# A change to a kernel

A Trainium2 kernel in raw Bass. Each change is traced through the code before it is run; then its result is given, and at the end why.

## The inputs

From the reference program:

~~~python
D_MODEL = 1024
BATCH = 1
SEQ = 512
DEPTH = 2
DEC_BATCH = 8
DEC_SEQ = 1
PAST_LEN = 2048
PAGE_SIZE = 128
EPS = 1e-6
N_SUB = 3
MACARON_W = 0.5
D_FF = 2816
HG_HEADS = 8
HG_KEY = 128
HG_VAL = 128
HG_WIDTH = HG_HEADS * HG_VAL
HG_CHUNK = 64
SSM_HEADS = 16
SSM_HEAD_DIM = 64
SSM_INNER = SSM_HEADS * SSM_HEAD_DIM
SSM_GROUPS = 4
SSM_STATE = 128
SSM_CONV = 4
SSM_CONV_CH = SSM_INNER + 2 * SSM_GROUPS * SSM_STATE
SSM_CHUNK = 64
AB_SIZES = (HG_HEADS * HG_KEY, HG_HEADS * HG_KEY, HG_WIDTH, HG_WIDTH, SSM_INNER, SSM_CONV_CH, SSM_HEADS)
AB_IN = sum(AB_SIZES)
AB_OUT = HG_WIDTH + SSM_INNER
MLA_HEADS = 16
MLA_Q_RANK = 512
MLA_KV_RANK = 256
MLA_NOPE = 128
MLA_ROPE = 64
MLA_V = 128
MLA_SCALE = (MLA_NOPE + MLA_ROPE) ** -0.5
ROPE_THETA = 10000.0
Q_BLOCK = 128
kernel_name = "hgrn2_ssd_mla_macaron_adaln_step"
F32 = jnp.float32
~~~

The reference program's inputs, by name, type and shape:

~~~text
x_prompt: float32 [1, 512, 1024]
x_sample: float32 [8, 1, 1024]
c_prompt: float32 [1, 1024]
c_sample: float32 [8, 1024]
state_hgrn: float32 [8, 8, 128, 128]
state_ssm: float32 [8, 16, 128, 64]
state_conv: float32 [8, 3, 2048]
cache_ckv: float32 [160, 128, 256]
cache_kpe: float32 [160, 128, 64]
page_table: int32 [8, 16]
ada_w: float32 [2, 1024, 9216]
ada_b: float32 [2, 9216]
norm_pre: float32 [2, 3, 1024]
norm_post: float32 [2, 3, 1024]
ffn_wg: float32 [2, 2, 1024, 2816]
ffn_wu: float32 [2, 2, 1024, 2816]
ffn_wd: float32 [2, 2, 2816, 1024]
w_in_ab: float32 [1024, 7184]
w_out_ab: float32 [2048, 1024]
hg_lb_logits: float32 [3, 1024]
hg_norm: float32 [1024]
ssm_conv_w: float32 [4, 2048]
ssm_conv_b: float32 [2048]
ssm_dt_bias: float32 [16]
ssm_a_log: float32 [16]
ssm_d: float32 [16]
ssm_norm: float32 [1024]
mla_w_dq: float32 [1024, 512]
mla_g_q: float32 [512]
mla_w_uq: float32 [512, 3072]
mla_w_dkv: float32 [1024, 320]
mla_g_kv: float32 [256]
mla_w_uk: float32 [256, 16, 128]
mla_w_uv: float32 [256, 16, 128]
mla_w_o: float32 [2048, 1024]
~~~

## The kernel

This version passes the check below. Parts that the changes do not touch are left out, as marked.

~~~python
from contextlib import ExitStack
import numpy as np
import concourse.bass as bass
from concourse import mybir
F32 = mybir.dt.float32
F32R = mybir.dt.float32r
BF16 = mybir.dt.bfloat16
I32 = mybir.dt.int32
ALU = mybir.AluOpType
ACT = mybir.ActivationFunctionType
AX_X = mybir.AxisListType.X
P = 128
D = 1024
DC = D // P
NP_ = 512
NB = 8
# ... lines 17 to 28 left out
HD = 64
MH = 16
RC = 2
ROPE = 64
PAGE = 128
NPAGE = 16
PAST = PAGE * NPAGE
QR_ = 32
QUARTERS = P // QR_
# ... lines 38 to 40 left out
PAGE_W = 4 * PAGE + 64
SCALE = float((128 + 64) ** -0.5)
NEG = -1e30
# ... lines 44 to 54 left out
def constants():
# ... lines 56 to 72 left out
    half = ROPE // 2
# ... lines 74 to 82 left out
    own = np.full((QR_, NB, NB), NEG)
# ... lines 84 to 120 left out
def build_program(nc, A, O):
    ctx = ExitStack()
    with ctx:
        def sb(name, shape, dt=F32):
# ... lines 125 to 131 left out
        def sem(name):
            return ctx.enter_context(nc.semaphore(name))
        PS = ctx.enter_context(nc.psum_tensor("PS", [P, 8, 512], F32))
# ... lines 135 to 140 left out
        Y, (HH,) = shared("sub_out", DC * T, [("hid_hi", [P, DC, T], F32R)])
        H, Y = (t[:, :].rearrange("p (a b) -> p a b", a=DC) for t in (H, Y))
# ... lines 143 to 147 left out
        W, (_, E0L, E1B, _, E1H) = shared(
            "weight_ring", 2 * WS * P,
            [("ring0", [P, 2 * DC * P], F32), ("early0_rest", [P, DC * P], BF16), ("early1_bf", [P, DC * P], BF16),
             ("ring1", [P, 2 * DC * P], F32), ("early1_hi", [P, DC * P], F32R)])
# ... lines 152 to 166 left out
        BIG, (GH_, GB, GL, MST), (_, OCH, OCB), (_, MIX_IN, _, GHB, GHL, GWL) = shared(
            "arena", 23600,
            [("gu_hi", [P, FC, T], F32R), ("gu_bf", [P, FC, T], BF16), ("gu_rest", [P, FC, T], BF16),
             ("mod_space", [P, 3 * P + 2 * DC * NSEQ], F32)],
            [("heads", [P, 2 * DC, T], F32), ("heads_hi", [P, 2 * DC, T], F32R), ("heads_bf", [P, 2 * DC, T], BF16)],
            [("hgrn_heads", [P, DC, T], F32), ("mixer_in", [P, DC, T], F32),
# ... lines 173 to 176 left out
        def const(name, rows=P):
# ... lines 178 to 182 left out
        class Arena:
            def __init__(self, t, start=0):
                self.t, self.at = t, start
            def take(self, *shape, rows=P):
                n = int(np.prod(shape))
                ap = self.t[0:rows, self.at:self.at + n]
                self.at += n
                assert self.at <= self.t.shape[1], self.at
                if len(shape) == 1:
                    return ap
                names = "abcd"[:len(shape)]
                return ap.rearrange(f"p ({' '.join(names)}) -> p {' '.join(names)}",
                                    **{k: v for k, v in zip(names, shape)})
        NORMED = Arena(BIG).take(DC, T)
        ar = Arena(MST)
# ... lines 198 to 200 left out
        ar = Arena(BIG)
        OC = ar.take(16, T)
# ... lines 203 to 223 left out
        yar = Arena(Y.rearrange("p a b -> p (a b)"))
# ... lines 225 to 231 left out
        ar = Arena(BIG, mix0)
# ... lines 233 to 267 left out
        assert ar.at <= HGRN_END
        SEG = EV[:, :, 0:NP_]
        yar = Arena(Y.rearrange("p a b -> p (a b)"))
        SM0 = yar.take(NB, GH, HD)
        CEX = yar.take(GH, NP_)
        SUU = CEX.rearrange("p a b -> p (a b)")[:, 0:2 * T].rearrange("p (a b) -> p a b", a=2)
        EAA = const("spare")[:, 0:16 * NB]
        ar = Arena(BIG, mix0)
        GQ = ar.take(4)
        GKV = ar.take(RC)
        CKV = ar.take(RC, T)
        KPE = ar.take(T)
        QL = ar.take(RC, MH, NB)
        QPS = ar.take(MH, NB, rows=ROPE)
        OL = ar.take(RC, MH, NB)
        CKVS = ar.take(RC, P, rows=NB)
        mla0 = ar.at
        CQ = Y[:, 0:4, :]
        CQH, CQB, CQL = HH[:, 4:8, :], GHB[:, 0:4, :], GHL[:, 0:4, :]
        QPE = H
        TMP = ar.take(T)
# ... lines 289 to 295 stand in the diff
        SMX = ar.take(2, 4)
        SNB = ar.take(2, 4)
        SRS = ar.take(2, 4)
# ... lines 299 to 302 left out
        def weights_of(qb):
            start = qb * (qb + 1) // 2 * P
            return PR[:, start:start + (qb + 1) * P]
        QLB = ar.take(RC, QR_)
        QPB = ar.take(2, QR_)
        PTD = ar.take(4, P)
        PTO = ar.take(QR_, rows=NB)
        DST = ar.take(10)
        ROW = ar.take(QR_ + P, rows=1)
        PD = ar.take(4, PAGE)
        PDO = ar.take(NB, rows=QR_)
        OP = ar.take(RC * P)
        WF = W[:, :, :].rearrange("p a b -> p (a b)")
        HEAD_W = 8 * P
        MLA_CONST = _COLS["neg"][1]
        war = Arena(WF, 2 * HEAD_W)
        yar = Arena(Y.rearrange("p a b -> p (a b)"))
# ... lines 320 to 329 stand in the diff
        const_in = sem("const_in")
        wait_passed = sem("wait_passed")
        w_arrived = [sem("w_arrived0"), sem("w_arrived1")]
# ... lines 333 to 439 left out
        m_cks = sem("m_cks")
        p_qc = sem("p_qc")
        p_perm = sem("p_perm")
# ... lines 443 to 452 stand in the diff
        p_pn = sem("p_pn")
        p_pt = sem("p_pt")
        p_ptc = sem("p_ptc")
        p_o = sem("p_o")
# ... lines 457 to 465 stand in the diff
        p_kv = sem("p_kv")
        p_kvc = sem("p_kvc")
        b_bc = sem("b_bc")
# ... lines 469 to 487 left out
        def pair(bank, cols=HT, rows=P):
# ... lines 489 to 491 left out
        def apart(eng):
            eng.sem_inc(wait_passed, 1)
# ... lines 494 to 497 left out
        GROUPS = {}
# ... lines 499 to 570 left out
        def _(sp):
            sp.dma_start(CT[:, :], A["const"]).then_inc(const_in, 16)
            sp.dma_start(X[:, :, :], A["x"]).then_inc(const_in, 16)
            sp.dma_start(CR, A["c"]).then_inc(const_in, 16)
            sp.dma_start(ADB[:, :, :], A["ada_b"]).then_inc(const_in, 16)
            sp.dma_start(NPRE[:, :, :], A["norm_pre"]).then_inc(const_in, 16)
            sp.dma_start(NPOST[:, :, :], A["norm_post"]).then_inc(const_in, 16)
            sp.dma_start(TABLE[:, :], A["page_table"]).then_inc(const_in, 16)
            def load(base, i, jj, tiles, src):
                slot = (base + jj) % 2
                sp.wait_ge(w_free, i * 2 + (base + jj + 1))
                sp.dma_start(W[:, slot, 0:tiles * P], src).then_inc(w_arrived[slot], 16)
# ... lines 583 to 587 left out
            def down(s, src, tiles, first):
# ... lines 589 to 591 left out
                def ada(i, jj):
                    if s < 5:
                        sp.wait_ge(mod_sums, i * 2 + ((s + 1) * 8 + jj + 1))
                        sp.dma_start(AD[:, :], A["ada_w"][i * 2 + ((s + 1) * 8 + jj)]).then_inc(ada_arrived, 16)
                if s == 1:
                    weights(0, 0)
                    weights(0, 1)
                    sp.wait_ge(part_done, ssm_group(SG_ - 1, 5) + 3)
# ... lines 600 to 612 left out
            for layer in range(2):
                ffn_up(layer * 3, layer * 2)
                down(layer * 3, A["ffn_wd"], FC, layer * 2 * DC)
                if layer == 0:
                    with sp.Fori(0, HG) as h:
                        for jj in range(2):
                            load(LOADS["hgrn"], h, jj, 16, A["w_hgrn"][h * 2 + jj])
                    with sp.Fori(0, SG_) as g:
                        for jj in range(2):
                            load(LOADS["ssm"], g, jj, 24, A["w_ssm"][g * 2 + jj])
                    down(1, A["w_out_ab"], 16, 0)
                else:
                    base = LOADS["latent"]
                    load(base, 0, 0, 16, A["mla_dq"][0])
                    load(base, 0, 1, 16, A["mla_dq"][1])
                    load(base, 0, 2, 24, A["mla_dkv"])
                    with sp.Fori(0, MH // 4) as i:
                        for jj in range(2):
                            load(LOADS["pairs"], i, jj, 24, A["mla_pairs"][i * 2 + jj])
                    base = LOADS["heads"]
                    sp.wait_ge(w_free, base + 2)
                    def head_weights(i, jj):
                        slot = (base + jj) % 2
                        sp.wait_ge(w_free, i * 2 + (base + jj + 1))
                        sp.dma_start(WF[:, slot * HEAD_W:(slot + 1) * HEAD_W],
# ... lines 638 to 647 stand in the diff
                        for jj in range(2):
                            pages_of(i, jj)
                            head_weights(i, jj + 2)
                    for jj in range(2):
                        pages_of(NB // 2 - 1, jj)
                    sp.wait_ge(k_free[0], NB // 2 + 1)
                    sp.wait_ge(w_free, LOADS["uv"] + 2)
# ... lines 655 to 660 stand in the diff
        @block.gpsimd
        def _(pool):
            pool.sem_inc(s_stored, 1)
            pool.sem_inc(st_ok, 1)
            pool.sem_inc(cv_ok, 1)
            pool.wait_ge(part_done, after_down(0))
            pool.wait_ge(acc_ready, 2)
            pool.dma_start(LB, A["lb_logits"]).then_inc(vec_in, 16)
            pool.dma_start(HVEC[:, 2, :], A["hg_norm"]).then_inc(vec_in, 16)
            pool.dma_start(CT2[:, :], A["mixer_const"]).then_inc(vec_in, 16)
            pool.dma_start(MSK[:, :, :], A["masks"]).then_inc(vec_in, 16)
            with pool.Fori(0, HG) as h:
                pool.wait_ge(h_done, h + 1)
                apart(pool)
                pool.dma_start(S0, A["state_hgrn"][h]).then_inc(s_loaded, 16)
                pool.wait_ge(h_s, h + 1)
                apart(pool)
                pool.dma_start(O["hgrn_prompt"][h], ST[:, NCH - 1, :]).then_inc(out_stored, 16)
                pool.wait_ge(s_new, h + 1)
                apart(pool)
                pool.dma_start(O["hgrn_sample"][h], S0).then_inc(out_stored, 16)
                pool.wait_ge(out_stored, h * 32 + 32)
                pool.sem_inc(s_stored, 1)
            pool.wait_ge(stage_done, 3 * HGRN_DONE)
            for dst, name in ((CW, "conv_w"), (DSK, "ssm_d"), (SNW, "ssm_norm"), (DTW, "w_dt"), (SMS[:, 0:2], "ssm_small")):
                pool.dma_start(dst, A[name]).then_inc(g_in, 16)
            pool.dma_start(STC, A["state_conv"][0]).then_inc(st_cin, 16)
            for g in range(SG_):
                pool.wait_ge(g_done, g + 1)
                pool.dma_start(SM0, A["state_ssm"][g]).then_inc(st_in, 16)
# ... lines 691 to 696 left out
                pool.sem_inc(cv_ok, 1)
                pool.wait_ge(g_conv, g * 4 + 4)
                if g + 1 < SG_:
                    pool.dma_start(STC, A["state_conv"][g + 1]).then_inc(st_cin, 16)
# ... lines 701 to 705 left out
                pool.sem_inc(st_ok, 1)
            pool.wait_ge(part_done, after_down(3))
            pool.wait_ge(acc_ready, 8)
            pool.dma_start(GQ, A["mla_gq"]).then_inc(m_cks, 16)
            pool.dma_start(GKV, A["mla_gkv"]).then_inc(m_cks, 16)
            pool.dma_start(CT2[:, MLA_CONST:], A["mixer_const"][:, MLA_CONST:]).then_inc(m_cks, 16)
            pool.wait_ge(m_norm, 4)
            pool.dma_start(O["ckv"], CKV).then_inc(out_stored, 16)
            pool.dma_start(O["kpe"], KPE[0:ROPE, :]).then_inc(out_stored, 16)
# ... lines 715 to 721 left out
        def _(pe):
            fence = fencer(pe)
            pe.sem_inc(w_free, 2)
# ... lines 725 to 937 left out
            def hgrn():
# ... lines 939 to 941 left out
                def head(h, more):
# ... lines 943 to 1033 left out
            def ssm():
# ... lines 1035 to 1039 left out
                product(0, [DTW[:, k, :] for k in range(DC)], rows_of(MIX_IN, DC), rows=16).then_inc(d_pe, 1)
# ... lines 1041 to 1053 left out
                def group_of_heads(g, more):
# ... lines 1055 to 1099 left out
                    for j in range(GH):
                        lo = (j % 2) * HD
# ... lines 1102 to 1128 left out
            def mla():
# ... lines 1130 to 1154 left out
                for c in range(3):
                    pe.wait_ge(m_copy, c + 2)
                    product(2 * (c + 1), tiles(slot, c * DC, DC), rows_of(H, DC)).then_inc(m_proj, 1)
                    if c == 0:
                        pe.wait_ge(m_copy, 4)
                        product(0, [ONES] * 4, rows_of(Y[:, 4:8, :], 4)).then_inc(m_ss, 1)
# ... lines 1161 to 1167 left out
                def queries(i, jj):
# ... lines 1169 to 1182 left out
                    for hh in range(2):
                        for r in range(RC):
                            last = pe.matmul(PS[:, 1, 3 * P + (hh * 2 + r) * NB:3 * P + (hh * 2 + r + 1) * NB],
                                             ukt[:, hh, r * P:(r + 1) * P], OC[:, i * 4 + (jj * 2 + hh), NP_:T],
                                             start=True, stop=True)
                    last.then_inc(p_ql, 1)
                def key_piece(n, hh):
                    if hh == 0:
                        w_ready(pe, LOADS["heads"], 0, n)
                    pe.wait_ge(p_kvc, 4 * n + 2 * hh)
                    for k in range(RC):
                        first = (LOADS["heads"] + n) % 2 * HEAD_W + (hh * 2 + k) * P
                        last = pe.matmul(PS[:, 4, :], WF[:, first:first + P], CKV[:, k, 0:NP_],
                                         start=(k == 0), stop=(k == RC - 1))
                    last.then_inc(p_kv, 1)
                def value_piece(n, half):
# ... lines 1199 to 1204 stand in the diff
                                             CKV[:, k, c * CH:(c + 1) * CH], uv[:, k, :],
                                             start=(k == 0), stop=(k == RC - 1))
                    last.then_inc(p_kv, 1)
# ... lines 1208 to 1221 stand in the diff
                        for qb in range(kb, 4):
                            last = pe.transpose(PS[:, kb, (qb - kb) * P:(qb - kb + 1) * P],
                                                weights_of(qb)[:, kb * P:(kb + 1) * P], IDENT)
                    last.then_inc(p_pt, 1)
                def mixed(n, hh):
                    pe.wait_ge(p_kvc, 4 * n + 4)
                    pe.wait_ge(p_ptc, n * 2 + hh + 1)
                    for kb in range(4):
                        last = pe.matmul(PS[:, 0, kb * P:NP_], VT[n % 2][:, kb, hh, :], keys_of(kb),
                                         start=(kb == 0), stop=(kb == 3))
# ... lines 1232 to 1242 stand in the diff
                                              start=(part == 0), stop=False)
                                else:
                                    half = part - RC
                                    pe.matmul(out[:, half * 64:half * 64 + 64], QPB[:, half, :],
                                              page[:, 4 * PAGE:4 * PAGE + 64], start=False, stop=(half == 1))
                    own = PS[0:QR_, 7, 256:256 + NB]
                    for r in range(RC):
                        pe.matmul(own, QLB[:, r, :], CKV[:, r, NP_:T], start=(r == 0), stop=False)
                    pe.matmul(own, QPB[0:ROPE, 0, :], KPE[0:ROPE, NP_:T], start=False, stop=True).then_inc(b_sc, 1)
# ... lines 1252 to 1270 stand in the diff
                    pe.wait_ge(b_row, n + 1)
                    pe.matmul(PS[:, 7, 392:393], ROW[:, QR_:QR_ + P], ONES[0:1, 0:1], start=True, stop=True)                        .then_inc(b_bc, 1)
                    pe.wait_ge(b_ex, n + 1)
                    for j in range(4):
                        pe.transpose(PS[:, 5, j * P:(j + 1) * P], PD[:, j, :], IDENT)
                    pe.transpose(PS[0:NB, 6, 0:QR_], PDO, IDENT[0:QR_, 0:QR_]).then_inc(b_pt, 1)
# ... lines 1277 to 1283 left out
                    if more:
                        key_piece(n + 1, 1)
# ... lines 1286 to 1291 left out
                    for r in range(RC):
# ... lines 1293 to 1295 left out
                with pe.Fori(0, MH // 4) as i:
                    for jj in range(2):
                        queries(i, jj)
# ... lines 1299 to 1304 stand in the diff
                last.then_inc(m_perm, 1)
                keep_busy(2, 10)
                for half in range(2):
                    key_piece(0, half)
                    value_piece(0, half)
# ... lines 1310 to 1314 left out
                for hh in range(8):
                    for k in range(RC):
                        last = pe.matmul(PS[:, 0, hh * NB:(hh + 1) * NB], W[:, slot, (k * 8 + hh) * P:(k * 8 + hh + 1) * P],
                                         OL[:, k, hh, :], start=(k == 0), stop=(k == RC - 1))
                last.then_inc(u_o, 1)
                pe.wait_ge(u_o, 1)
                pe.sem_inc(w_free, 1)
                slot = w_ready(pe, LOADS["uv"], 0, 1)
                for hh in range(8):
                    for k in range(RC):
                        last = pe.matmul(PS[:, 1, hh * NB:(hh + 1) * NB], W[:, slot, (k * 8 + hh) * P:(k * 8 + hh + 1) * P],
                                         OL[:, k, 8 + hh, :], start=(k == 0), stop=(k == RC - 1))
                last.then_inc(u_o, 1)
                pe.wait_ge(u_o, 2)
                pe.sem_inc(w_free, 1)
# ... lines 1330 to 1346 left out
        def _(act):
# ... lines 1348 to 1359 left out
            def pre_squares(n, hf, chunks):
                for c in chunks:
                    if n:
                        act.wait_ge(x_ready, piece(n - 1, hf, c))
                    act.activation(Y[:, c, side(hf)], X[:, c, side(hf)], ACT.Square).then_inc(pre_sq, 1)
# ... lines 1365 to 1370 left out
            def normed(n, hf, c):
                cols = prompt_half(hf)
# ... lines 1373 to 1382 left out
                if n == 1:
                    act.drain()
                    act.activation(GHB[:, c, side(hf)], dst[:, c, side(hf)], ACT.Copy).then_inc(bf_ready, 1)
            def cut_parts(src, hi, bf):
                act.activation(hi, src, ACT.Copy).then_inc(w_hi_ready, 1)
                act.activation(bf, src, ACT.Copy).then_inc(w_bf_ready, 1)
# ... lines 1389 to 1458 left out
            def down(s):
                stage, mixer = ("down", s), s % 3 == 1
                base, loads, _ = GROUPS[stage]
# ... lines 1462 to 1504 left out
                if mixer:
                    for c in range(2 * DC):
                        if c % DC == 0:
                            cut(0, 0, c // DC)
                        if c % 2:
                            act.activation(OCH[:, c, :], OC[:, c, :], ACT.Copy).then_inc(oc_hi, 1)
                        act.activation(OCB[:, c, :], OC[:, c, :], ACT.Copy).then_inc(oc_bf, 1)
# ... lines 1512 to 1526 left out
            def hgrn():
# ... lines 1528 to 1548 left out
                def head(h, more):
# ... lines 1550 to 1561 left out
                    act.activation(two(VF), pair(6), ACT.Copy).then_inc(h_vf, 1)
# ... lines 1563 to 1565 left out
                    act.activation(VV.rearrange("p a b -> p (a b)"), PS[:, 6, :], ACT.Copy).then_inc(h_v, 1)
# ... lines 1567 to 1575 left out
                    act.activation(KDT.rearrange("p a b -> p (a b)"), PS[:, 4, :], ACT.Copy).then_inc(h_kdt, 1)
# ... lines 1577 to 1593 left out
            def ssm():
# ... lines 1595 to 1609 left out
                act.sem_inc(g_r, 1)
                def raw(g, c, ahead=0):
                    act.wait_ge(part_done, ssm_group(g, c) + (6 * ahead + 3))
                    act.activation(two(XR[:, c, :]), pair(XBANK[c]), ACT.Copy).then_inc(g_raw, 1)
                act.wait_ge(cv_ok, 1)
                raw(0, 0)
                def group_of_heads(g, more):
# ... lines 1617 to 1627 left out
                    act.activation(BTK.rearrange("p a b -> p (a b)"), PS[:, 6, :], ACT.Copy).then_inc(g_btk, 1)
# ... lines 1629 to 1635 left out
                    for j in range(GH):
                        act.wait_ge(g_seg, g * 4 + (j + 1))
                        act.activation(SEG[:, j, :], SEG[:, j, :], ACT.Exp).then_inc(g_sege, 1)
                        if j == 1:
                            projected(g, 5)
                            act.activation(two(GZ[:, 1, :]), pair(ZBANK[1]), ACT.Copy).then_inc(g_zraw, 1)
# ... lines 1642 to 1661 left out
            def mla():
# ... lines 1663 to 1668 left out
                for c in range(4):
                    act.wait_ge(m_proj, c + 1)
                    if c % 2:
                        act.sem_inc(w_free, 1)
                    act.activation(two(CQ[:, c, :]), pair(2 * c), ACT.Copy)
                    act.activation(two(Y[:, 4 + c, :]), pair(2 * c), ACT.Square).then_inc(m_copy, 1)
# ... lines 1675 to 1687 left out
                def queries(i, jj, more):
                    n = i * 2 + jj
                    for c in range(3):
# ... lines 1691 to 1694 left out
                        act.activation(two(dst), pair(QBANK[c]), ACT.Copy).then_inc(p_qc, 1)
# ... lines 1696 to 1703 left out
                for c in range(4):
                    last = act.activation(CQB[:, c, :], CQ[:, c, :], ACT.Copy)
                last.then_inc(m_copy, 1)
                act.wait_ge(m_proj, 7)
                act.sem_inc(w_free, 1)
                act.activation(two(QR), pair(6), ACT.Copy).then_inc(m_copy, 1)
                act.wait_ge(m_ss, 2)
                inv_rms(m_root, RC * P)
                act.wait_ge(m_norm, 4)
                with act.Fori(0, MH // 4 - 1) as i:
                    for jj in range(2):
                        queries(i, jj, True)
                for jj in range(2):
                    queries(MH // 4 - 1, jj, jj == 0)
# ... lines 1718 to 1724 stand in the diff
                        act.sem_inc(w_free, 1)
                    act.activation(VT[jj % 2][:, 2 * half:2 * half + 2].rearrange("p a b c -> p (a b c)"), PS[:, 4, :],
                                   ACT.Copy).then_inc(p_kvc, 1)
                def exponentials(i, jj, hh):
                    for at, qb in enumerate((3, 2, 1, 0)):
                        act.wait_ge(p_mx, i * 16 + (jj * 8 + hh * 4 + at + 1))
                        act.activation(weights_of(qb), PS[:, qb, 0:(qb + 1) * P], ACT.Exp,
                                       bias=SNB[:, hh, qb:qb + 1], scale=SCALE,
                                       accum_out=SRS[:, hh, qb:qb + 1]).then_inc(p_pr, 1)
                def transposed(i, jj, hh):
                    act.wait_ge(p_pt, i * 4 + (jj * 2 + hh + 1))
                    for kb in range(4):
                        last = act.activation(keys_of(kb), PS[:, kb, 0:NP_ - kb * P], ACT.Copy)
# ... lines 1738 to 1747 stand in the diff
                                   scale=SCALE, accum_out=DST[:, 4:5])
                    act.activation(PDO, PDO, ACT.Exp, bias=DST[0:QR_, 3:4], scale=SCALE,
                                   accum_out=DST[0:QR_, 5:6])
                    act.drain().then_inc(b_ex, 1)
                    if more:
                        key_piece(i, jj + 1, 0)
                    mixed(i, jj, 0)
                    act.wait_ge(b_pt, n + 1)
                    act.activation(PTD.rearrange("p a b -> p (a b)"), PS[:, 5, :], ACT.Copy)
                    act.activation(PTO, PS[0:NB, 6, 0:QR_], ACT.Copy).then_inc(b_ptc, 1)
                    act.wait_ge(b_all, n + 1)
                    act.activation(DST[:, 9:10], DST[:, 2:3], ACT.Exp, bias=DST[:, 8:9], scale=SCALE).then_inc(b_w, 1)
# ... lines 1760 to 1771 stand in the diff
                    key_piece(0, 0, half)
                    value_piece(0, 0, half)
                with act.Fori(0, MH // 4 - 1) as i:
# ... lines 1775 to 1780 left out
                for n in range(2):
                    act.activation(OC[:, 8 * n:8 * n + 8, NP_:T],
                                   PS[:, n, 0:8 * NB].rearrange("p (a b) -> p a b", a=8), ACT.Copy)
# ... lines 1784 to 1804 left out
        def _(dve):
            fence = fencer(dve)
            tt, ts, stt = dve.tensor_tensor, dve.tensor_scalar, dve.scalar_tensor_tensor
            dve.sem_inc(mod_sums, 1)
            dve.sem_inc(gu_taken, 2)
            dve.sem_inc(y_taken, 2)
            dve.sem_inc(part_done, 2)
            dve.sem_inc(p_oc, 2)
            dve.sem_inc(p_qc, 3)
            dve.sem_inc(p_qp, 1)
            dve.sem_inc(p_qlt, 1)
            dve.sem_inc(h_done, 1)
            dve.sem_inc(h_ptk, 2)
            def bcast(ap, axis, n):
                ap = ap.unsqueeze(axis)
                shape = list(ap.shape)
                shape[axis] = n
                return ap.to_broadcast(shape)
            def mod_copy(s, i, jj):
                dve.wait_ge(mod_sums, i * 2 + (s * 8 + jj + 2))
                if s == 0:
                    dve.sem_inc(w_free, 1)
# ... lines 1827 to 1845 left out
            def add_half(s, hf):
# ... lines 1847 to 1849 left out
                if hf:
                    dve.sem_inc(y_taken, 1)
            def cut_of(stage):
                base = LOADS[stage]
                def cut(i, jj, j):
# ... lines 1855 to 1858 left out
                    tt(WL_[:, buf, 0:n], W[:, slot, j * DC * P:j * DC * P + n], WH[:, buf, 0:n].bitcast(F32),
                       ALU.subtract).then_inc(w_rest_ready, 1)
                    if j == per_load(stage) - 1:
                        dve.drain()
                        dve.wait_ge(w_bf_ready, g + 1)
                        dve.sem_inc(w_free, 1)
# ... lines 1865 to 1875 left out
            def pre_norm(n, hf):
                ffn = n % 3 != 1
                dst = NORMED if ffn else MIX_IN if n == 1 else H
                cols, past = prompt_half(hf), slice(NP_, T)
# ... lines 1880 to 1895 left out
                def scaled(c):
# ... lines 1897 to 1899 left out
                    else:
                        tt(dst[:, c, cols], X[:, c, cols], R[:, cols], ALU.mult).then_inc(xr_ready, 1)
                scaled(0)
                scaled(1)
                for c in range(DC):
                    if n != 4:
                        dve.wait_ge(hid_ready, piece(n, hf, c))
                    if ffn:
                        stt(HL[:, c, cols], dst[:, c, cols], MOD[:, c, 0:1], HH[:, c, cols].bitcast(F32), ALU.add,
                            ALU.subtract).then_inc(rest_ready, 1)
# ... lines 1910 to 1916 left out
            def post_norm(s, hf):
                past = slice(NP_, T)
                cols = prompt_half(hf)
# ... lines 1920 to 1924 left out
                for c in range(0, DC, 2):
# ... lines 1926 to 1928 left out
                    for cc in range(c, c + 2):
                        tt(X[:, cc, side(hf)], X[:, cc, side(hf)], Y[:, cc, side(hf)], ALU.add).then_inc(x_ready, 1)
            def cut_rest(g, src, rest, hi):
                dve.wait_ge(w_hi_ready, g + 1)
                tt(rest, src, hi.bitcast(F32), ALU.subtract).then_inc(w_rest_ready, 1)
            def cut_pair(s, n):
# ... lines 1935 to 1943 left out
                dve.sem_inc(w_free, 1)
            def ffn_up(s, f):
                cut, cut_next = cut_of(("up", s)), cut_of(("down", s))
                def finish(i, jj):
# ... lines 1948 to 1955 left out
                    tt(GL[:, n, :], gu, GH_[:, n, :].bitcast(F32), ALU.subtract).then_inc(gu_ready, 1)
# ... lines 1957 to 1980 left out
            def down(s):
# ... lines 1982 to 1994 left out
                def tail():
# ... lines 1996 to 1998 left out
                    if groups == 3:
# ... lines 2000 to 2003 left out
                        dve.sem_inc(w_free, 1)
# ... lines 2005 to 2014 left out
                if s % 3 == 1:
                    for c in range(2 * DC):
# ... lines 2017 to 2023 left out
                        tt(OCL[:, c, :], OC[:, c, :], OCH[:, c, :].bitcast(F32), ALU.subtract).then_inc(oc_rest, 1)
# ... lines 2025 to 2034 left out
            def ssm_cut(g, c, ahead=0):
# ... lines 2036 to 2038 left out
                if c % 3 == 2:
                    dve.drain()
                    dve.wait_ge(w_bf_ready, ssm_group(g, c) + (6 * ahead + 1))
                    dve.sem_inc(w_free, 1)
            def hgrn_cut(h, c, ahead=0):
# ... lines 2044 to 2046 left out
                if c in (QUERY, GATE):
                    dve.drain()
                    dve.wait_ge(w_bf_ready, hgrn_group(h, c) + (4 * ahead + 1))
                    dve.sem_inc(w_free, 1)
            def hgrn():
# ... lines 2052 to 2066 left out
                tt(LB, LB, bcast(LMX, 1, 3), ALU.subtract).then_inc(lb_exp, 1)
# ... lines 2068 to 2093 left out
                def head(h, more):
# ... lines 2095 to 2097 left out
                    tt(KD.rearrange("p (a b) -> p a b", b=CH), B4[:, :, CH - 1:CH].to_broadcast([P, NCH, CH]), B4,
                       ALU.subtract).then_inc(h_d, 1)
                    for n, m in enumerate(LEVELS):
# ... lines 2101 to 2104 left out
                        tt(d[:, :, 0, :], ref, b[:, :, 0, :], ALU.subtract).then_inc(h_d, 1)
# ... lines 2106 to 2131 left out
                    for n in range(1 + len(LEVELS)):
# ... lines 2133 to 2142 left out
                        if n == 0:
                            tt(AB, src, bcast(const("fold")[:, 0:QR_], 1, NCH), ALU.mult).then_inc(h_ptk, 1)
# ... lines 2145 to 2181 left out
            def ssm():
# ... lines 2183 to 2214 left out
                dve.sem_inc(g_done, 1)
# ... lines 2216 to 2329 left out
            def mla():
# ... lines 2331 to 2344 left out
                def pair_of_heads(i, jj, more):
# ... lines 2346 to 2350 left out
                    rotate(QPE[:, n, :], 4).then_inc(p_qp, 1)
# ... lines 2352 to 2361 left out
                    dve.sem_inc(w_free, 1)
# ... lines 2363 to 2375 left out
                rotate(KPE, 4).then_inc(m_norm, 1)
# ... lines 2377 to 2385 left out
                def row_max(n, hh, qb):
                    dve.wait_ge(p_sc, n * 8 + (hh * 4 + 4 - qb))
# ... lines 2388 to 2392 left out
                    ts(SNB[:, hh, qb:qb + 1], SMX[:, hh, qb:qb + 1], -SCALE, None, ALU.mult).then_inc(p_mx, 1)
                def normalise(n, hh, qb):
                    p = weights_of(qb)
                    dve.wait_ge(p_pr, n * 8 + (hh * 4 + 4 - qb))
                    dve.reciprocal(SRI[:, hh, qb:qb + 1], SRS[:, hh, qb:qb + 1])
                    dve.drain()
                    ts(p, p, SRI[:, hh, qb:qb + 1], None, ALU.mult).then_inc(p_pn, 1)
# ... lines 2400 to 2405 left out
                def queries(b):
                    dve.tensor_copy(QLB[:, :, 0:MH], QL[:, :, :, b])
                    dve.tensor_copy(QPB[0:ROPE, 0, 0:MH], QPS[:, :, b])
                    dve.tensor_copy(QPB[ROPE:P, 1, 0:MH], QPS[:, :, b])
                    dve.drain().then_inc(b_q, 1)
                def own_max(b):
                    dve.wait_ge(b_sc, b + 1)
                    tt(PDO, PS[0:QR_, 7, 256:256 + NB], const("own", QR_)[:, bass.ds(b * NB, NB)], ALU.add)
                    dve.reduce_max(DST[:, 0:1], PS[:, 6, :], AX_X)
                    dve.drain()
                    dve.reduce_max(DST[0:QR_, 1:2], PDO, AX_X)
# ... lines 2417 to 2421 left out
                def common_max(b):
                    dve.wait_ge(b_mt, b + 1)
                    dve.reduce_max(ROW[:, 0:QR_], PS[0:1, 7, 264:264 + P].rearrange("p (a b) -> p b a", a=QUARTERS), AX_X)
                    dve.drain()
                    ts(ROW[:, QR_:QR_ + P].rearrange("p (a b) -> p a b", a=QUARTERS),
# ... lines 2427 to 2438 stand in the diff
                    tt(DST[:, 7:8], DST[:, 7:8], DST[:, 9:10], ALU.mult)
                    dve.drain()
                    dve.wait_ge(b_o, b + 1)
# ... lines 2442 to 2459 stand in the diff
                for jj in range(2):
                    step(MH // 4 - 1, jj, jj == 0)
                fence()
# ... lines 2463 to 2558 left out
def kernel(**inputs):
# ... lines 2560 to 2564 left out
    A = {n: nc.dram_tensor(f"in_{n}", a.shape, _mybir.dt.from_np(a.dtype), kind="ExternalInput").ap()
# ... lines 2566 to 2573 left out
    def rows(a):
# ... lines 2575 to 2584 left out
~~~

## The check

Each version is built for the chip and then run in the instruction-level simulator with its race detector on. The run must end, and the outputs must be finite and agree with the reference within bounds. A version can fail by a data race, a semaphore race, a deadlock, NaN or inf, wrong values, a read of memory that it has not written, or a refusal by the build. The simulator fills memory that was never written with NaN and refuses most reads of bytes that still belong to an earlier tile.

## Change 1, to the kernel above

~~~diff
--- before.py
+++ after.py
@@ -289,7 +289,7 @@
         QR = ar.take(T)
         SQL = ar.take(2, T)
         ar = Arena(BIG, mla0)
-        KN = ar.take(2, NP_)
+        KNB, KNL = (ar.take(NP_).bitcast(BF16).rearrange("p (a b) -> p a b", a=2) for _ in range(2))
         VT = [ar.take(NCH, 2, P) for _ in range(2)]
         PR = ar.take(10 * P)
         PTR = ar.take(10 * P)
@@ -320,10 +320,16 @@
         aar = Arena(AD)
         car = Arena(PARTS)
         mar = Arena(PARTS, _WIDTH[1])
-        PAGES = [[yar.take(PAGE_W) for _ in range(7)] + [war.take(PAGE_W) for _ in range(7)]
-                 + [ar.take(PAGE_W) for _ in range(2)],
-                 [aar.take(PAGE_W) for _ in range(5)] + [car.take(PAGE_W) for _ in range(6)] + [mar.take(PAGE_W)]
-                 + [ar.take(PAGE_W) for _ in range(4)]]
+        EARLY_PAGES = [[war.take(PAGE_W) for _ in range(7)] + [ar.take(PAGE_W)],
+                       [car.take(PAGE_W) for _ in range(6)] + [mar.take(PAGE_W), ar.take(PAGE_W)]]
+        LATE_PAGES = [aar.take(PAGE_W) for _ in range(5)] + [ar.take(PAGE_W) for _ in range(3)]
+        def page_at(jj, quarter, q):
+            return (EARLY_PAGES[jj] if quarter < 2 else LATE_PAGES)[2 * q + quarter % 2]
+        har = Arena(HH.rearrange("p a b -> p (a b)"))
+        KNH, QNH, QPH, KPH = har.take(2, NP_), har.take(NP_), har.take(NP_), har.take(NP_)
+        yar = Arena(Y.rearrange("p a b -> p (a b)"), har.at)
+        QNB, QNL, KPS2 = (yar.take(NP_ // 2).bitcast(BF16) for _ in range(3))
+        QPS2 = yar.take(NP_).bitcast(BF16).rearrange("p (a b) -> p a b", a=2)
         assert car.at <= MLA_CONST
         TABLE = sb("page_table", [1, NB * NPAGE], I32)
         stage_done = sem("stage_done")
@@ -443,10 +449,6 @@
         p_qp = sem("p_qp")
         p_ql = sem("p_ql")
         p_qlt = sem("p_qlt")
-        p_v = sem("p_v")
-        p_vc = sem("p_vc")
-        p_k = sem("p_k")
-        p_kc = sem("p_kc")
         p_sc = sem("p_sc")
         p_mx = sem("p_mx")
         p_pr = sem("p_pr")
@@ -457,9 +459,14 @@
         p_oc = sem("p_oc")
         k_in = [sem("k_in0"), sem("k_in1")]
         k_free = [sem("k_free0"), sem("k_free1")]
+        k_late_in = sem("k_late_in")
+        k_late_free = sem("k_late_free")
+        key_rest_done = sem("key_rest_done")
+        rope_key_hi = sem("rope_key_hi")
+        query_hi = sem("query_hi")
+        query_rest_done = sem("query_rest_done")
         b_q = sem("b_q")
         b_sc = sem("b_sc")
-        b_mx = sem("b_mx")
         b_ex = sem("b_ex")
         b_m = sem("b_m")
         b_mt = sem("b_mt")
@@ -638,10 +645,15 @@
                                      A["mla_pairs"][i * 2 + jj][:, 12 * P:20 * P]).then_inc(w_arrived[slot], 16)
                     def pages_of(i, jj):
                         sp.wait_ge(k_free[jj], i + 1)
-                        for pg in range(NPAGE):
-                            page = sp.value_load(TABLE[0:1, bass.ds(i * (2 * NPAGE) + (jj * NPAGE + pg), 1)],
-                                                 min_val=0, max_val=A["pages"].shape[0] - 1)
-                            sp.dma_start(PAGES[jj][pg], A["pages"][page]).then_inc(k_in[jj], 16)
+                        for quarter in range(4):
+                            if quarter == 2:
+                                sp.wait_ge(k_late_free, i * 2 + (jj + 1))
+                            for q in range(QUARTERS):
+                                pg = 4 * q + quarter
+                                page = sp.value_load(TABLE[0:1, bass.ds(i * (2 * NPAGE) + (jj * NPAGE + pg), 1)],
+                                                     min_val=0, max_val=A["pages"].shape[0] - 1)
+                                sp.dma_start(page_at(jj, quarter, q), A["pages"][page])\
+                                  .then_inc(k_in[jj] if quarter < 2 else k_late_in, 16)
                     head_weights(0, 0)
                     head_weights(0, 1)
                     with sp.Fori(0, NB // 2 - 1) as i:
@@ -655,6 +667,7 @@
                     load(LOADS["uv"], 0, 0, 16, A["mla_uv"][0])
                     load(LOADS["uv"], 0, 1, 16, A["mla_uv"][1])
                     sp.wait_ge(k_free[1], NB // 2 + 1)
+                    sp.wait_ge(k_late_free, NB + 1)
                     down(4, A["mla_wo"], 16, 0)
                 ffn_up(layer * 3 + 2, layer * 2 + 1)
                 down(layer * 3 + 2, A["ffn_wd"], FC, (layer * 2 + 1) * DC)
@@ -1199,6 +1212,7 @@
                     slot = (LOADS["heads"] + n) % 2
                     uv = WF[:, slot * HEAD_W + 4 * P:(slot + 1) * HEAD_W].rearrange("p (a b) -> p a b", a=2)
                     pe.wait_ge(p_kvc, 4 * n + 2 * half + 1)
+                    pe.wait_ge(key_rest_done, 2 * n + half + 1)
                     for c in (2 * half, 2 * half + 1):
                         for k in range(RC):
                             last = pe.matmul(PS[:, 4, (c % 2) * 256:(c % 2 + 1) * 256],
@@ -1208,14 +1222,19 @@
                 def scores(n, hh):
                     lo = hh * ROPE
                     pe.wait_ge(p_kvc, 4 * n + 2 * hh + 1)
+                    pe.wait_ge(key_rest_done, 2 * n + hh + 1)
+                    pe.wait_ge(query_hi, 3 * n + hh + 2)
+                    pe.wait_ge(query_rest_done, 3 * n + hh + 2)
                     for qb in (3, 2, 1, 0):
                         if qb == 0:
                             pe.wait_ge(p_oc, n * 2 + hh + 2)
-                        pe.matmul(PS[:, qb, 0:(qb + 1) * P], OC[:, 2 * n + hh, qb * P:(qb + 1) * P],
-                                  KN[:, hh, 0:(qb + 1) * P], start=True, stop=False)
-                    for qb in (3, 2, 1, 0):
-                        pe.matmul(PS[:, qb, 0:(qb + 1) * P], QPE[lo:lo + ROPE, n, qb * P:(qb + 1) * P],
-                                  KPE[lo:lo + ROPE, 0:(qb + 1) * P], start=False, stop=True).then_inc(p_sc, 1)
+                        rows, cols = slice(qb * P, (qb + 1) * P), slice(0, (qb + 1) * P)
+                        out = PS[:, qb, cols]
+                        pe.matmul(out, QNH[:, rows], KNH[:, hh, cols], start=True, stop=False)
+                        pe.matmul(out, QPH[lo:lo + ROPE, rows], KPH[lo:lo + ROPE, cols], start=False, stop=False)
+                        pe.matmul(out, QNB[:, rows], KNL[:, hh, cols], start=False, stop=False)
+                        pe.matmul(out, QNL[:, rows], KNB[:, hh, cols], start=False, stop=False)
+                        pe.matmul(out, QPS2[:, hh, rows], KPS2[:, cols], start=False, stop=True).then_inc(p_sc, 1)
                 def transposes(n, hh):
                     pe.wait_ge(p_pn, n * 8 + hh * 4 + 4)
                     for kb in range(4):
@@ -1232,11 +1251,13 @@
                     last.then_inc(p_o, 1)
                 def page_scores(i, jj):
                     pe.wait_ge(b_q, i * 2 + (jj + 1))
-                    pe.wait_ge(k_in[jj], i * (16 * NPAGE) + 16 * NPAGE)
+                    pe.wait_ge(k_in[jj], i * (8 * NPAGE) + 8 * NPAGE)
                     for quarter in range(4):
+                        if quarter == 2:
+                            pe.wait_ge(k_late_in, (i * 2 + (jj + 1)) * (8 * NPAGE))
                         for part in range(4):
                             for q in range(QUARTERS):
-                                page = PAGES[jj][4 * q + quarter]
+                                page = page_at(jj, quarter, q)
                                 out = PS[q * QR_:(q + 1) * QR_, 6, quarter * PAGE:(quarter + 1) * PAGE]
                                 if part < RC:
                                     pe.matmul(out, QLB[:, part, :], page[:, part * PAGE:(part + 1) * PAGE],
@@ -1252,19 +1273,21 @@
                 def page_mix(i, jj):
                     pe.wait_ge(b_ptc, i * 2 + (jj + 1))
                     pe.wait_ge(b_all, i * 2 + (jj + 1))
-                    for j in range(4):
+                    for j in (2, 3, 0, 1):
                         for q in range(QUARTERS):
-                            pe.matmul(PS[q * QR_:(q + 1) * QR_, 7, 0:RC * P], PTD[:, j, q * QR_:(q + 1) * QR_],
-                                      PAGES[jj][4 * q + j][:, 2 * PAGE:4 * PAGE], start=(j == 0),
-                                      stop=(j == 3 and q > 0))
+                            last = pe.matmul(PS[q * QR_:(q + 1) * QR_, 7, 0:RC * P], PTD[:, j, q * QR_:(q + 1) * QR_],
+                                             page_at(jj, j, q)[:, 2 * PAGE:4 * PAGE], start=(j == 2),
+                                             stop=(j == 1 and q > 0))
+                        if j == 3:
+                            last.then_inc(k_late_free, 1)
                     pe.matmul(PS[0:QR_, 7, 0:RC * P], PTO, CKVS.rearrange("p a b -> p (a b)"),
                               start=False, stop=True).then_inc(b_o, 1)
                 def step(n, more):
                     scores(n, 0)
                     page_scores(n // 2, n % 2)
+                    if more:
+                        key_piece(n + 1, 0)
                     transposes(n, 0)
-                    if more:
-                        key_piece(n + 1, 0)
                     pe.wait_ge(b_m, n + 1)
                     pe.matmul(PS[0:1, 7, 264:264 + P], DST[:, 2:3], IDENT, start=True, stop=True).then_inc(b_mt, 1)
                     mixed(n, 0)
@@ -1299,6 +1322,7 @@
                 fence()
                 for bb in range(2):
                     pe.sem_inc(k_free[bb], 1)
+                pe.sem_inc(k_late_free, 1)
                 keep_busy(2, 8)
                 for r in range(RC):
                     last = pe.transpose(PS[0:NB, 5, r * P:(r + 1) * P], CKV[:, r, NP_:T], IDENT)
@@ -1718,7 +1742,17 @@
                 fence()
                 def key_piece(i, jj, hh):
                     act.wait_ge(p_kv, i * 8 + (4 * jj + 2 * hh + 1))
-                    act.activation(KN[:, hh, :], PS[:, 4, :], ACT.Copy).then_inc(p_kvc, 1)
+                    act.activation(KNH[:, hh, :], PS[:, 4, :], ACT.Copy)
+                    act.activation(KNB[:, hh, :], PS[:, 4, :], ACT.Copy).then_inc(p_kvc, 1)
+                def query_parts(i, head):
+                    q = OC[:, i * 4 + head, 0:NP_]
+                    act.activation(QNB, q, ACT.Copy)
+                    act.activation(QNH, q, ACT.Copy).then_inc(query_hi, 1)
+                def rope_parts(i, jj):
+                    q = QPE[:, i * 2 + jj, 0:NP_]
+                    for hh in range(2):
+                        act.activation(QPS2[0:ROPE, hh, :], q[hh * ROPE:(hh + 1) * ROPE, :], ACT.Copy)
+                    act.activation(QPH, q, ACT.Copy).then_inc(query_hi, 1)
                 def value_piece(i, jj, half):
                     act.wait_ge(p_kv, i * 8 + (4 * jj + 2 * half + 2))
                     if half:
@@ -1738,10 +1772,12 @@
                     last.then_inc(p_ptc, 1)
                 def mixed(i, jj, hh):
                     act.wait_ge(p_o, i * 4 + (jj * 2 + hh + 1))
+                    apart(act)
                     act.activation(OC[:, i * 4 + (jj * 2 + hh), 0:NP_], PS[:, 0, :], ACT.Copy).then_inc(p_oc, 1)
                 def step(i, jj, more):
                     n = i * 2 + jj
                     exponentials(i, jj, 0)
+                    query_parts(i, 2 * jj + 1)
                     transposed(i, jj, 0)
                     act.wait_ge(b_m, n + 1)
                     act.activation(PD.rearrange("p a b -> p (a b)"), PS[:, 6, :], ACT.Exp, bias=DST[:, 3:4],
@@ -1760,12 +1796,18 @@
                     exponentials(i, jj, 1)
                     if more:
                         value_piece(i, jj + 1, 0)
+                        query_parts(i, 2 * jj + 2)
                     transposed(i, jj, 1)
                     if more:
                         key_piece(i, jj + 1, 1)
+                        rope_parts(i, jj + 1)
                     mixed(i, jj, 1)
                     if more:
                         value_piece(i, jj + 1, 1)
+                act.activation(KPS2[ROPE:P, :], KPE[ROPE:P, 0:NP_], ACT.Copy)
+                act.activation(KPH, KPE[:, 0:NP_], ACT.Copy).then_inc(rope_key_hi, 1)
+                query_parts(0, 0)
+                rope_parts(0, 0)
                 act.wait_ge(m_perm, 2)
                 act.activation(CKVS.rearrange("p a b -> p (a b)"), PS[0:NB, 5, 0:RC * P], ACT.Copy)
                 for half in range(2):
@@ -2427,12 +2469,25 @@
                        bcast(ROW[:, 0:QR_], 1, QUARTERS), -SCALE, None, ALU.mult).then_inc(b_row, 1)
                     dve.wait_ge(b_bc, b + 1)
                     dve.tensor_copy(DST[:, 8:9], PS[:, 7, 392:393]).then_inc(b_all, 1)
-                def combine(b, jj):
+                def key_rest(i, jj, hh):
+                    dve.wait_ge(p_kvc, i * 8 + (4 * jj + 2 * hh + 1))
+                    tt(KNL[:, hh, :], PS[:, 4, :], KNH[:, hh, :].bitcast(F32), ALU.subtract).then_inc(key_rest_done, 1)
+                def query_rest(i, jj, hh):
+                    dve.wait_ge(query_hi, i * 6 + (3 * jj + 2 * hh + 1))
+                    tt(QNL, OC[:, i * 4 + (2 * jj + hh), 0:NP_], QNH.bitcast(F32), ALU.subtract).then_inc(query_rest_done, 1)
+                def rope_rest(i, jj):
+                    dve.wait_ge(query_hi, i * 6 + (3 * jj + 2))
+                    for hh in range(2):
+                        own = slice(hh * ROPE, (hh + 1) * ROPE)
+                        last = tt(QPS2[ROPE:P, hh, :], QPE[own, i * 2 + jj, 0:NP_], QPH[own, :].bitcast(F32), ALU.subtract)
+                    last.then_inc(query_rest_done, 1)
+                def page_sum(b):
                     dve.wait_ge(b_ex, b + 1)
                     tt(DST[:, 6:7], DST[:, 4:5], DST[:, 5:6], ALU.add)
                     dve.drain()
                     dve.wait_ge(b_w, b + 1)
                     tt(DST[:, 6:7], DST[:, 6:7], DST[:, 9:10], ALU.mult).then_inc(b_sum, 1)
+                def combine(b, jj):
                     dve.wait_ge(b_tot, b + 1)
                     dve.reciprocal(DST[:, 7:8], PS[:, 7, 393:394])
                     dve.drain()
@@ -2442,18 +2497,35 @@
                     dve.sem_inc(k_free[jj], 1)
                     ts(OP, PS[:, 7, 0:RC * P], DST[:, 7:8], None, ALU.mult)
                     dve.drain().then_inc(b_on, 1)
+                def page_out(b):
                     dve.wait_ge(b_oc, b + 1)
                     dve.tensor_copy(OL[:, :, :, b], PS[:, 7, 432:432 + RC * MH].rearrange("p (a b) -> p a b", a=RC))
                 def step(i, jj, more):
                     n = i * 2 + jj
                     softmax(n, 0)
                     own_max(n)
+                    query_rest(i, jj, 1)
                     common_max(n)
+                    if more:
+                        key_rest(i, jj + 1, 0)
                     softmax(n, 1)
+                    page_sum(n)
+                    if more:
+                        query_rest(i, jj + 1, 0)
+                        key_rest(i, jj + 1, 1)
                     combine(n, jj)
+                    if more:
+                        rope_rest(i, jj + 1)
+                    page_out(n)
                     if more:
                         queries(n + 1)
                 queries(0)
+                dve.wait_ge(rope_key_hi, 1)
+                tt(KPS2[0:ROPE, :], KPE[0:ROPE, 0:NP_], KPH[0:ROPE, :].bitcast(F32), ALU.subtract)
+                query_rest(0, 0, 0)
+                rope_rest(0, 0)
+                for hh in range(2):
+                    key_rest(0, 0, hh)
                 with dve.Fori(0, MH // 4 - 1) as i:
                     for jj in range(2):
                         step(i, jj, True)
~~~

### Trace

1. Hunks in order.
- Arena: `KN` becomes bf16 `KNB`, `KNL` in the same 1024 words.
- Pages: `EARLY_PAGES[jj]` (8 each), shared `LATE_PAGES` (8). f32r `KNH, QNH, QPH, KPH` come from `HH`; bf16 `QNB, QNL, KPS2, QPS2` from `Y` after `har.at`.
- Semaphores: four removed, six added, `b_mx` removed.
- SP `pages_of`: early on `k_in[jj]`, late on `k_late_in` behind `k_late_free`; a final wait for `NB + 1`.
- PE: `value_piece` waits `key_rest_done`; `scores` has five matmuls per bank; page waits split; `page_mix` order 2,3,0,1; `key_piece(n+1,0)` moves before `transposes`; `k_late_free` is primed.
- ACT: `key_piece` makes two copies of bank 4; new `query_parts`, `rope_parts`; `apart` in `mixed`; prologue.
- DVE: `key_rest`, `query_rest`, `rope_rest`; `combine` is split; prologue.

2. Space and names. `har` takes 1024+3·512 = 2560 words. `yar` then takes 3·256+512 = 1280, ending at 3840, under DC·T, since T exceeds 512 (8·512 = 4096). The two ranges are disjoint. `ar` takes 1+1+3 = 5 pages against 2+4 = 6 before. `war`, `car`, `mar`, `aar` keep 7, 6, 1, 5. `page_at` indexes `2*q + quarter%2` = 0..7. The printed lines that were left unchanged use none of the removed semaphores.

3. Late pages. PE primes `k_late_free` to 1. SP for n waits n+1, and `page_mix(n)` at j==3 raises it to n+2. Totals: n=0 needs 1, n=7 needs 8, the end value is 9 = `NB + 1`. The Trainium skill, TensorE page, states that matmuls end in program order, so `last` covers the j=2 and j=3 reads and the earlier score reads. `k_late_in` gains 8·16 = 128 per n, and the wait is (n+1)·128. Batch n+1 cannot issue before PE has passed wait n, so no other increments can meet it. `k_in[jj]` gains 128 per i, and the wait is 128i+128. `start=(j == 2)` opens each quadrant of bank 7 once. The counts agree.

4. Cycle through SP? `pages_of(i,1)` now blocks until `page_mix(2i)`, and `head_weights(i,3)` follows it. Pair 2i+3 is first used in step 2i+2, after that `page_mix`. `head_weights(i,2)` follows late pages of n=2i, which need only `page_mix(2i-1)`. No cycle arises.

5. Counter values. `query_hi` order: Q(head 0)=1, rope 0=2, then per step n: Q(2n+1)=3n+3, Q(2n+2)=3n+4, rope n+1=3n+5. `query_rest` waits 3n+2hh+1, giving 1, 3, then 4 for n=1; `rope_rest` waits 3n+2, giving 2, 5. `query_rest_done` follows the same order. `scores` waits 3n+hh+2: 2, 3, 5, 6 and finally 24. `key_rest` waits `p_kvc` 4n+2hh+1, the key copy. `key_rest_done` reaches 2n+hh+1 as PE expects. All agree.

6. Overwrites of single buffers. `query_parts(2n+1)` follows `exponentials(n,0)`, whose `p_mx` waits chain through `p_sc` to the last matmul of `scores(n,0)`, itself behind `query_rest_done`. So PE and DVE readers of `QNH`, `QNB` are done. `QNL` is written behind `query_hi`, and inherits the order. `rope_parts(n+1)` and both `key_piece` copies follow the `exponentials` of the scores that read the old values. `KPS2[0:ROPE]` precedes the DVE increments that `scores(0,0)` waits on. The first ACT writes into `HH`/`Y` over `CQH`, `CQ` follow ACT's `fence()`; the body of `fencer` is left out.

7. `OC` overwritten by ACT `mixed`: `p_o` comes after `scores(n,hh)`, which waited on `query_rest_done`, so the DVE read is finished.

8. Bank 4, ACT against DVE. `key_rest` starts after `then_inc(p_kvc, 1)` on the second copy; ScalarE's queue is FIFO, and both are reads. The next ACT read of bank 4 is `value_piece`, behind `p_kv`, behind PE's `key_rest_done` wait. The next PE write after every key piece is a value piece with that wait, provided the order key, value alternates as the `p_kv` numbering 4n+2hh+1, 4n+2half+2 demands. `KNH` is written by the first copy while the increment rides on the second; ScalarE is strict FIFO, and DVE waits on the later one.

9. Moved `key_piece(n+1,0)` on PE. It waits `p_kvc` ≥ 4n+4, the copy in ACT `value_piece(n,1)`, issued at the end of ACT step n−1 (prologue for n=0). Its PE producer belongs to step n−1 by the same numbering; lines 1277 to 1291 are partly left out. DVE order: `key_rest(n+1,0)` follows `common_max`, needs ACT `key_piece` after `b_ex`, which needs `b_m` from `own_max`. Then `softmax(n,1)` follows. `common_max` needs `b_bc`, after `mixed(n,0)` on PE, which needs `p_oc`-free inputs `p_ptc` and `p_kvc` 4n+4. `scores(n,1)` waits `p_oc` 2n+3 from ACT `mixed(n,0)`, ahead of it in ACT order only `key_piece`. No cycle in the printed lines. Later: `page_sum` needs `b_w`, from ACT after `b_pt`, `b_all`; `query_rest(n+1,0)` needs ACT past `value_piece(n+1,0)`, needing `key_rest_done` 2n+3, already given. `key_rest(n+1,1)` precedes `combine`; it needs PE `key_piece(n+1,1)`, and whether a `b_on` wait precedes that lies in lines 1277 to 1283, left out.

10. Arithmetic. Nope part: QH·KH + QB·KL + QL·KB. Rope part: QPH·KPH, then rows 0:64 give bf16(q)·(k−kh) and rows 64:128 give (q−qh)·bf16(k). This needs `KPE[64:128]` to equal `KPE[0:64]`; the old `KPE[lo:lo + ROPE]` with lo=64 against head 1 required exactly that. Each bank now runs its group whole, with `start=True` only first.

11. Operand legality. `rope_rest` hh=0: inputs `QPE[0:64]` and `QPH[0:64]` both start at partition 0, hh=1 both at 64; only the output shifts. The Trainium skill, VectorE page, puts the refusal on differing input start partitions, which does not occur. ACT copies 64:128 to 0:64, a quadrant-aligned shift; the Trainium skill does not say it is refused. `key_rest` has one PSUM input. Matmul operands pair f32r with f32r and bf16 with bf16. `QNH` and the others are written under the name `HH` before reads; the bf16 views `QNB`, `QNL`, `KPS2`, `QPS2` are written under `Y`. The K=64 matmul for hh=1 sits at rows 64:128 between full-row matmuls into the same bank. The full-row ones occupy its rows, unlike two disjoint row tiles, but the check's treatment of mixed tile sizes in one bank is not printed.

12. Weighing. No printed line gives a certain fault. The riskiest new access is DVE's read of bank 4 in `key_rest`, closed by `dve.wait_ge(p_kvc, ...)` before and `pe.wait_ge(key_rest_done, 2 * n + half + 1)` after. Remaining risks: the 64-row matmul between full-row writes, the unseen PE order around `b_on`, and the first reuse of `HH`. The forecast is a pass, with moderate confidence.

Verdict before the run: it passes the check (chance of passing: 60 in 100).

### Result

The version passed the check. It also gave the right result on a Trainium2 chip.

## Why change 1 passed

A near version failed with a data race:

~~~text
PsumBankConflict: PSUM bank conflict (core 0): DVE READ(PS) and the earlier Activation READ(PS) both use PSUM bank 4, partitions 0-31, and nothing orders them: the earlier instruction is Activation instruction #1366 and engine DVE is only synchronized with Activation instructions through #1365.
Prior Instruction I-16135 : ACT Activation out=[dt.bfloat16@arena_set+21564:[[47200, 128], [1, 512]]] in=[dt.float32@PS_set+2048:[[4096, 128], [1, 512]], 0, 1, 0] func=ActivationFunctionType.Copy  update:S[p_kvc]++1
[cut]
~~~

From that version to this one:

~~~diff
--- before.py
+++ after.py
@@ -462,5 +462,4 @@
         k_late_in = sem("k_late_in")
         k_late_free = sem("k_late_free")
-        key_hi = sem("key_hi")
         key_rest_done = sem("key_rest_done")
         rope_key_hi = sem("rope_key_hi")
@@ -1744,5 +1743,5 @@
                 def key_piece(i, jj, hh):
                     act.wait_ge(p_kv, i * 8 + (4 * jj + 2 * hh + 1))
-                    act.activation(KNH[:, hh, :], PS[:, 4, :], ACT.Copy).then_inc(key_hi, 1)
+                    act.activation(KNH[:, hh, :], PS[:, 4, :], ACT.Copy)
                     act.activation(KNB[:, hh, :], PS[:, 4, :], ACT.Copy).then_inc(p_kvc, 1)
                 def query_parts(i, head):
@@ -2472,5 +2471,5 @@
                     dve.tensor_copy(DST[:, 8:9], PS[:, 7, 392:393]).then_inc(b_all, 1)
                 def key_rest(i, jj, hh):
-                    dve.wait_ge(key_hi, i * 4 + (2 * jj + hh + 1))
+                    dve.wait_ge(p_kvc, i * 8 + (4 * jj + 2 * hh + 1))
                     tt(KNL[:, hh, :], PS[:, 4, :], KNH[:, hh, :].bitcast(F32), ALU.subtract).then_inc(key_rest_done, 1)
                 def query_rest(i, jj, hh):
~~~

The weakest place is PSUM bank 4, which now has two reading engines. ACT's `key_piece` copies `PS[:, 4, :]` twice, into `KNH` and then `KNB`, and DVE's new `key_rest` reads it as well. The Trainium skill, PSUM page, states that two engines on one bank and quadrant at once collide, read against read included. The message enforces the same rule.

The line that keeps it right is `dve.wait_ge(p_kvc, i * 8 + (4 * jj + 2 * hh + 1))`. `p_kvc` is raised by the second, `KNB` copy, and the values 1, 3, 5 … 31 are those of the key copies. On the other side, `pe.wait_ge(key_rest_done, 2 * n + half + 1)` holds back the value matmuls, and through `p_kv` ACT's next read.

The near version waited on `key_hi`, raised by the first copy. That made `KNH` ready but left the `KNB` copy free to overlap. The message names that copy: I-16135, bf16 output, input `PS_set+2048` (4·512, bank 4), update `p_kvc`. It is #1366, while DVE was synchronized only through #1365, likely the `KNH` copy. The DVE reader is not named and is likely `key_rest`. No chip run of the near version is shown.

The trace in hindsight. Step 8 decided it: it tied `key_rest` to the increment on the second copy, and step 12 named that access as riskiest. It never stated that two reads collide.

Step 9 has one false phrase: "ahead of it in ACT order only `key_piece`". `exponentials`, `query_parts`, `transposed` and the page Exp activations also precede `mixed(i, jj, 0)`. The counts hold on recount (3840, 128, 9, 24, 2n+3).

Steps 2 (T), 6 (`fencer`), 8 and 9 (PE order, `b_m`, `b_on`) and 10 (`KPE` halves) rested on left-out lines. The pass settles those for the check, along with the 64-row matmul and the partition-shifted copies. The chip run also gave the right result.

To carry over. When a change gives a PSUM bank a second reading engine, check that its wait covers the other engine's last access to that bank, not merely the copy whose output it needs. Check also that the bank's next writer waits for the new reader.
